# A change to a kernel

A Trainium2 kernel in raw Bass. Each change is traced through the code before it is run; then its result is given, and at the end why.

## The inputs

From the reference program:

~~~python
D_MODEL = 1024
BATCH = 1
SEQ = 256
DEPTH = 1
GLA_HEADS = 4
GLA_DK = 128
GLA_DV = 256
GLA_RANK = 16
GLA_TAU = 16.0
GLA_CHUNK = 64
GLA_QK = GLA_HEADS * GLA_DK
GLA_V = GLA_HEADS * GLA_DV
SGU_GROUPS = 8
SGU_CH = D_MODEL // SGU_GROUPS
SGU_W = SGU_GROUPS * SGU_CH
SGU_CHUNK = 128
PEER_HEADS = 8
PEER_NKEYS = 128
PEER_NEXP = PEER_NKEYS * PEER_NKEYS
PEER_DQ = 256
PEER_TOPK = 16
PEER_BLOCK = 128
EPS = 1e-6
IN_SIZES = (GLA_QK, GLA_QK, GLA_V, GLA_V, GLA_RANK, SGU_W, SGU_W, D_MODEL, D_MODEL)
IN_WIDTH = sum(IN_SIZES)
IN_SPLITS = [int(s) for s in np.cumsum(IN_SIZES)[:-1]]
DEPTH_2 = 2
GRID_W = 64
CTX_LEN = 256
ROPE_THETA = 10000.0
Q_BLOCK = 128
MLA_HEADS = 4
MLA_Q_RANK = 256
MLA_KV_RANK = 128
MLA_NOPE = 64
MLA_ROPE = 32
MLA_V = 64
DIFF_HEADS = 4
DIFF_QK = 32
DIFF_V = 2 * DIFF_QK
GQA_HEADS = 8
GQA_KV_HEADS = 2
GQA_DIM = 64
GQA_GROUP = GQA_HEADS // GQA_KV_HEADS
MIX_WIDTH = MLA_HEADS * MLA_V + DIFF_HEADS * DIFF_V + GQA_HEADS * GQA_DIM
def setup_inputs(seed=0):
    out = dict(first_inputs(seed))
    for name, value in second_inputs(seed + 1).items():
        if name != "x":
            out[name + "_2"] = value
    return out
def setup_inputs(seed=0):
    import zlib
    import numpy as np
    out = dict(_drawn_inputs(seed))
    spreads = {}
    factors = {'b_ada': 4.124,
     'norm1_w': 8.0,
     'w_alpha_up': 2.741,
     'b_alpha': 8.0,
     'gla_norm_w': 8.0,
     'sgu_ln_w': 8.0,
     'sgu_ln_b': 8.0,
     'sgu_b': 8.0,
     'norm2_w': 8.0,
     'peer_w_q': 8.0,
     'peer_keys1': 8.0,
     'peer_keys2': 8.0,
     'peer_down': 8.0,
     'peer_up': 8.0,
     'final_norm_w': 2.899,
     'g_attn_pre_2': 2.919,
     'g_mla_q_2': 8.0,
     'g_mla_kv_2': 6.572,
     'lambda_q2_2': 4.18,
     'lambda_k2_2': 7.059,
     'g_diff_sub_2': 24.616,
     'g_gqa_q_2': 8.0,
     'g_gqa_k_2': 8.0,
     'g_ffn_post_2': 2.893,
     'g_attn_post_2': 4.615,
     'lambda_q1_2': 8.0,
     'lambda_k1_2': 8.0}
    for name, (base, spread) in spreads.items():
        noise = np.random.default_rng([zlib.crc32(name.encode()), seed]).standard_normal(out[name].shape)
        drawn = base * np.exp(spread * noise) if base else spread * noise
        out[name] = __import__('jax').numpy.asarray(drawn.astype(out[name].dtype))
    for name, factor in factors.items():
        out[name] = (out[name] * factor).astype(out[name].dtype)
    return out
~~~

## The kernel

This version passes the check below. Parts that the changes do not touch are left out, as marked.

~~~python
import itertools
from contextlib import ExitStack
import numpy as np
import concourse.bass as bass
from concourse import mybir
ALU = mybir.AluOpType
ACT = mybir.ActivationFunctionType
AX = mybir.AxisListType
F32 = mybir.dt.float32
F32R = mybir.dt.float32r
U32 = mybir.dt.uint32
P = 128
# ... lines 13 to 18 left out
NSPL = 3
# ... lines 20 to 35 left out
for _name, _w in [("ident", 128), ("iota", 128), ("cosS", 32), ("sinS", 32), ("cosL", 64), ("sinL", 64), ("half", 20)]:
# ... lines 37 to 56 left out
    def at(self, *key):
        return self.known.get(key, ("start", 1)) if self.counting else self.known[key]
class Engine:
    def __init__(self, e, name, points):
        self.e, self.name, self.points = e, name, points
        self.stage, self.own, self.passed = "start", None, {}
    def wait_ge(self, *at):
        for p in at:
            if p is not None and self.passed.get(p[0], 0) < p[1]:
                self.passed[p[0]] = p[1]
                self.e.wait_ge(self.points.sem(p[0]), p[1])
# ... lines 68 to 191 left out
def make_plan():
# ... lines 193 to 195 left out
    last = ada_steps(l1, range(48))
# ... lines 197 to 276 left out
    side = weave(ffn_steps(0, 1), last[:24])
    plan += weave(out0[1:2] + out0[4:] + pre_steps(0, 0), side[:-14]) + side[-14:] + [("mods", 1, "a")]
    kv1 = qkv_steps(1, 1, False)
    ffn = weave(ffn_steps(0, 0)[:-3], last[24:]) + [("mods", 1, "f")]
# ... lines 281 to 293 left out
    return plan + out_steps(1, 0) + pre_steps(1, 0) + ffn_steps(1, 0) + [("done",)]
# ... lines 295 to 299 left out
ORDER, CHUNKS = [], {}
# ... lines 301 to 304 left out
IS_SPLIT = [k[0] not in ("ada", "ada2") for k in ORDER]
SPLITS = [n for n in range(len(ORDER)) if IS_SPLIT[n]]
SPLIT_NO = {n: k for k, n in enumerate(SPLITS)}
PASSED = list(itertools.accumulate(IS_SPLIT))
def lead(n):
    return min(SPLITS[min(PASSED[n] - 1 + LEAD, len(SPLITS) - 1)], n + NRAW) + 1 if PASSED[n] else n + LEAD + 1
def program(nc, dram, out_d, xs_d, as_d, vec_d, T):
    with ExitStack() as st:
# ... lines 313 to 318 left out
        SPL = sb("SPL", NSPL * 2048, F32R)
# ... lines 320 to 339 left out
        def source(key):
# ... lines 341 to 343 left out
            lo, hi = key[-1]
            return a[:, lo:hi]
        def width(n):
            return ORDER[n][-1][1] - ORDER[n][-1][0]
        def raw(n):
            return RAW[:, (n % NRAW) * 1024:(n % NRAW) * 1024 + width(n)]
        def split(n):
            z = (SPLIT_NO[n] % NSPL) * 2048
            return SPL[:, z:z + width(n)], SPL[:, z + 1024:z + 1024 + width(n)]
# ... lines 353 to 402 left out
        S = [room(1024) for _ in range(3)]
# ... lines 404 to 455 left out
        for l, s in ((0, 0), (0, 1), (1, 0), (1, 1)):
# ... lines 457 to 465 left out
            if (l, s) != (1, 1):
                q["QM3"], q["QD3"], q["QG3"] = q_views(l, s)
                W = 256 if s else 512
                for name, a, end in ROWS[(l, s)]:
# ... lines 470 to 474 left out
                    assert a <= end
# ... lines 476 to 486 left out
        def turned(l, s, n, i):
            q = QS[(l, s)]
            c = slice(i * P, (i + 1) * P)
# ... lines 490 to 509 left out
        def score_in(l, s, n):
            kind, h, i, u = UNITS[n]
            q, kv, c = QS[(l, s)], kv_of(l, s), slice(i * P, (i + 1) * P)
            if kind == 0:
                return q["QM3"][0:96, h, c], [v[0][0:96, h] for v in kv]
            if kind == 1:
                d = 2 * h + u
                r = slice(32 * (d % 4), 32 * (d % 4) + 32)
                return q["QD3"][r, d // 4, c], [v[1][r, d // 4] for v in kv]
            r = slice(64 * (h % 2), 64 * (h % 2) + 64)
# ... lines 520 to 565 left out
        def sync_program(e):
            sp = Engine(e, "sp", T)
            for n, key in enumerate(ORDER):
                if n >= NRAW:
                    if IS_SPLIT[n - NRAW]:
                        sp.wait_ge(T.at("hi", n - NRAW), T.at("lo", n - NRAW))
                    else:
                        sp.wait_ge(T.at("times", n - NRAW))
                e.dma_start(raw(n), source(key)).then_inc(*T.up(f"raw{n % NRAW}", 16, [("raw", n)]))
# ... lines 575 to 580 left out
        def gpsimd_program(e):
# ... lines 582 to 584 left out
            def power(out, a, n, *key):
                pool.wait_ge(T.at("rs_a", *key))
                e.tensor_tensor(out, a, con["half"][:, 0:n], ALU.pow).then_inc(*pool.up(("rs_p",) + key))
# ... lines 588 to 595 left out
            def sil2(l):
                if l == 0:
                    pool.wait_ge(T.at("full", ("g", 63)), T.at("kept", NA - 3), T.at("hl", ("peer", NA - 2)),
                                 T.at("hl", ("peer", NA - 1)))
# ... lines 600 to 646 left out
                pool.wait_ge(T.at("full", ("av", l, s, 5)) if k == "a" else T.at("scaled", ("op", l, s, 3)))
                row_of((l, s, k), QS[(l, s)]["gB"])
            def mod_rows(l, s):
                pool.wait_ge(T.at("full", ("av", l, 0, 5)))
                for n in ("A", "B"):
                    row_of((l, s, "f", n), NORM[(l, s, "f")][n + "r"])
            def c_in():
                pool.wait_ge(T.at("mul", ("peer", 99)), T.at("saved"))
                row_of("peer", gB2)
                load("x3", R[:, 0:2048], xs_d[:, :])
                load("xc", LX[1], dram["ctx"].rearrange("b (i p) d -> p (b i) d", p=P))
                load("srow", srow, dram["rows"][4096:4736].partition_broadcast(P))
                load("fn", fn, dram["rows"][3072:4096].partition_broadcast(P))
            def nT(t, i, k):
                if (i, k) == (1, 1) and t[2:] == ("a",):
                    l, s = t[:2]
                    q = QS[(l, s)]
                    pool.wait_ge(T.at("hT", t, 1), T.at("full", ("nT", t, 1, 1)))
                    load(f"wkvb{l}{s}", q["wkvb"], dram["wkvb"][l])
                    if q["wqb"] is not None:
                        load(f"wqb{l}{s}", q["wqb"], dram["wqb"][l])
            def scl(l, s, n):
                off = 56 if n == "k" else 62
                power(stat(off + 2, 2, s), stat(off, 2, s), 2, "scl", l, s, n)
            def gn_a(l, s):
                n = 2 * (10 - QS[(l, s)]["n0"])
                power(stat(88, n, s), stat(68, n, s), n, "gn", l, s)
            def an_a(l, s, k):
                power(stat(10, 2, s), stat(8, 2, s), 2, "an", l, s, k)
            def df_a(l, s):
                power(stat(144, 8, s), stat(136, 8, s), 8, "diff", l, s)
            steps = {"vt": turn_rows, "gB": gB, "AB": mod_rows, "sil": sil, "sil2": sil2, "norm_a": norm, "norm_k": norm, "mix_in": mix_in, "AT": at_, "ln": ln, "on": on,
                     "top_in": top_in, "c_in": c_in, "nT": nT, "scl": scl, "gn_a": gn_a,
                     "an_a": an_a, "df_a": df_a}
            for step in PLAN:
                pool.stage = STAGE.get(step[0], "layer")
                if step[0] in steps:
                    steps[step[0]](*step[1:])
        @block.scalar
        def scalar_program(e):
            act = Engine(e, "act", T)
            def A(out, in_, func, *points, bias=0.0, scale=1.0, accum=None):
                if accum is None:
                    ins = e.activation(out, in_, func, bias=bias, scale=scale)
                else:
                    ins = e.activation(out, in_, func, bias=bias, scale=scale, accum_out=accum)
                ins.then_inc(*act.up(*points))
            def split_hi(n):
                act.stage = "ring"
# ... lines 696 to 703 stand in the diff
                    A(junk, x3[:, i, :], ACT.Square, *(points if i else ()), accum=ss[:, i:i + 1])
            def spread(key, dst):
                act.wait_ge(T.at("full", key))
                A(dst, ps(*key), ACT.Copy, ("out", key), key)
            def turn_hi(key, Hs, i, k):
                act.wait_ge(T.at("full", key))
                A(Hs[0][:, 4 * k:4 * k + 4, i * P:(i + 1) * P], v2(ps(*key), 4), ACT.Copy, ("turned",) + key)
            def sil_():
                e.dma_start(crow, dram["rows"][4736:5760].partition_broadcast(P)).then_inc(*T.up("d_crow", 16, [("crow_in",)]))
                e.dma_start(cols[:, :], dram["cols"][:, :]).then_inc(*T.up("d_cols", 16, [("cols",)]))
                e.dma_start(cons[:, :], dram["cons"][:, :]).then_inc(*T.up("d_cons", 16, [("cons",)]))
                act.wait_ge(T.at("crow_in"))
                A(crow, crow, ACT.Silu, ("crow",))
            def sil3(l):
                act.wait_ge(T.at(f"crow2_{l}"))
                A(crow2, crow2, ACT.Silu, ("crow2", l))
            def norm_a(t):
                n = NORM[t]
                if t == "h2":
                    return
                act.wait_ge({"h1": T.at("x"), "fin": T.at("x2", 3), (0, 0, "a"): T.at("fin")}.get(t, T.at("xc")))
                junk = yb if n["ht"] is None else n["ht"][:, 0:1024]
                squares(n["x3"], ss_of(t)[0], junk, ("ss", t))
            def nT(t, i, k):
                n = NORM[t]
                if t in ROWNORM:
                    turn_hi(("nT", t, i, k), H[n["s"]], i, k)
                    return
                ht3, Hs = v2(n["ht"], 8), H[n["s"]]
                c = slice(i * P, (i + 1) * P)
                if k == 0:
                    key = ("nT", t, i, 0)
                    act.wait_ge(T.at("full", key), {"h1": T.at("A1"), "h2": T.at("A2")}.get(t) or T.at("mods", t[0], t[2]))
                    for m in range(4):
                        A(ht3[:, m, c], ps(*key)[:, m * P:(m + 1) * P], ACT.Identity, ("out", key),
                          scale=n["A"][:, m:m + 1], bias=n["B"][:, m:m + 1])
                else:
                    act.wait_ge(T.at("nT1", t, i), act.own)
                    A(Hs[0][:, :, c], ht3[:, :, c], ACT.Copy, ("hH", t, i))
            def mix_in():
                act.wait_ge(T.at("walr"))
                A(walr2[0], walr, ACT.Copy, ("walr_hi",))
            def qk(j):
                act.wait_ge(T.at("full", ("qk", j)))
                dst = (qT if j < 2 else kT)[:, (j % 2) * 512:(j % 2) * 512 + 512]
                A(dst, ps("qk", j), ACT.Copy, ("out", ("qk", j)))
            def decay(n):
                if n == 0:
# ... lines 752 to 777 left out
            def ktT_(i):
                act.wait_ge(T.at("full", ("ktT", i)))
                A(ktT[:, i * 512:(i + 1) * 512], ps("ktT", i), ACT.Copy, ("out", ("ktT", i)))
            def at_(i):
                act.wait_ge(T.at("full", ("AT", i)))
                A(AT[:, i * 512:(i + 1) * 512], ps("AT", i), ACT.Copy, ("out", ("AT", i)), ("AT", i))
# ... lines 784 to 800 left out
            def wq(h):
# ... lines 802 to 804 left out
                A(qh[h % 2], ps("wq", h), ACT.Copy, ("out", ("wq", h)))
            def sc(h):
                act.wait_ge(T.at("full", ("sc", h)))
                A(SC[:, h * 512:(h + 1) * 512], ps("sc", h), ACT.Copy, ("out", ("sc", h)))
# ... lines 809 to 813 left out
            def selT(i):
                key = ("selT", i)
                act.wait_ge(T.at("full", key))
                A(TMP[:, 2048:2816].rearrange("p (n t) -> p n t", n=3)[:, :, i * P:(i + 1) * P],
                  v2(ps(*key)[:, 0:384], 3), ACT.Copy, ("out", key), key)
            def g(n):
# ... lines 820 to 825 left out
                four = slice(4 * t4, 4 * t4 + 4)
                A(G3[0][:, :, four], src[:, 0:NE, :], ACT.Copy)
                A(G3[1][:, :, four], src[:, NE:P, :], ACT.Copy, ("out", key), ("G", t4))
            def hidden_hi(key):
                n = hidden[key]
                act.wait_ge(T.at("mul", key))
                if n >= 3:
                    act.wait_ge(T.at("second", hids[n - 3]))
                A(hid(key)[0], hid_act(key), ACT.Copy, ("hh", key))
            def hidden_free(key):
                n, slots = hidden[key], 4 if key[0] == "peer" else 3
                if n >= slots:
                    act.wait_ge(T.at("hl", hids[n - slots]))
# ... lines 839 to 861 left out
            def turn_rows(l):
                key, n = ("vt", l), turned_mod[l].shape[1]
                act.wait_ge(T.at("full", key))
                A(vec_at[l][0:n, :], ps(*key)[0:n, 0:P], ACT.Copy, ("out", key))
# ... lines 866 to 868 left out
                A(TMP[0:m, 2688:2816], ps(*key)[0:m, P:2 * P], ACT.Copy, ("out", key))
# ... lines 870 to 873 left out
            def pj(l, s, j):
# ... lines 875 to 877 left out
                if j == 7:
                    A(q["PM3"][:, :, 256:416], v2(ps(*key)[:, 0:320], 2), ACT.Copy, ("out", key))
                elif j == 0:
                    A(q["PM3"][:, :, 0:256], p2, ACT.Copy, ("out", key))
                elif j in (4, 5):
                    if (l, s) != (1, 1):
                        act.wait_ge(T.at("full", ("tr", l, s, "pd", 1)))
                    A(q["PG3"][:, :, (j - 4) * 256:(j - 3) * 256], p2, ACT.Copy, ("out", key))
                elif j == 6:
                    A(q["PG3"][:, :, 512:640], p2[:, :, 0:128], ACT.Copy)
                    A(q["VV3"][:, :, 512:640], p2[:, :, 128:256], ACT.Copy, ("out", key))
                elif j == 3:
                    A(q["VV3"][:, :, 256:512], p2, ACT.Copy, ("out", key))
                else:
                    if (l, s) == (1, 1):
                        act.wait_ge(T.at("kk", l, s))
                    A(q["PD3"][:, :, (j - 1) * 256:j * 256], p2, ACT.Copy, ("out", key))
# ... lines 895 to 908 left out
            def lr2(l, s, n, i):
                if n == "q":
                    key = ("lr2", l, s, n, i)
                    act.wait_ge(T.at("full", key), T.at("full", ("tr", l, s, "ka", 1)))
                    A(QS[(l, s)]["KA"][:, i * 384:(i + 1) * 384], ps(*key)[:, 0:384], ACT.Copy, ("out", key))
            def tr_(l, s, n, i):
# ... lines 915 to 917 left out
                for d, f, c, scale in dst:
                    A(d, v2(ps(*key)[0:rows, f * P:(f + c) * P], c), ACT.Copy, ("out", key), scale=scale)
# ... lines 920 to 927 left out
            def at(l, s, n):
                key, W = ("at", l, s, n), 256 if s else 512
                g, i = head_of(n), UNITS[n][2]
                act.wait_ge(T.at("full", key))
                if g >= 2:
                    act.wait_ge(T.at("pv", l, s, g - 2))
                A(weights_t(l, s, g)[:, :, i * P:(i + 1) * P], v2(ps(*key)[:, 0:W], W // P), ACT.Copy, ("out", key))
            def ao(l, s, p):
                key = ("av", l, s, p)
                act.wait_ge(T.at("full", key))
                A(H[s][0][:, block_of(p), :], ps(*key)[:, 0:256], ACT.Copy, ("turned",) + key)
            def ad(l, s, p):
                key = ("av", l, s, p)
                act.wait_ge(T.at("full", key))
                A(v2(QS[(l, s)]["Yf"], 2)[:, p + 2, :], ps(*key)[:, 0:256], ACT.Copy, ("out", key))
            def dT(l, s):
                key = ("dT", l, s)
                act.wait_ge(T.at("full", key))
                A(H[s][0][:, 2:4, :], v2(ps(*key), 2), ACT.Copy, ("turned",) + key)
# ... lines 947 to 963 left out
            def fs(l, s, j):
                key = (l, s, j)
                act.wait_ge(T.at("full", ("fs", l, s, j)))
                hidden_free(key)
                A(hid_act(key), ps("fs", l, s, j)[:, 0:256], ACT.Silu, ("silu",) + key)
            def fz(l, s, j):
                hidden_hi((l, s, j))
            def fo(l, s):
                for c in range(4):
                    key = ("fy", l, s, c)
                    act.wait_ge(T.at("full", key))
                    A(QS[(l, s)]["junk"][:, 512 * c:512 * c + 512], ps(*key), ACT.Square,
                      ("squared", key), ("an_s", l, s, "f"), accum=stat(40 + 4 * (c // 2) + c % 2, 1, s))
            steps = {"sil": sil_, "sil3": sil3, "norm_a": norm_a, "nT": nT, "mix_in": mix_in, "qk": qk, "decay": decay,
                     "v": project("v", vt, ACT.Copy), "sv": project("sv", sv, ACT.Gelu), "su": project("su", su, ACT.Gelu),
                     "r": gate_("r", ACT.Silu), "ga": gate_("ga", ACT.Sigmoid), "gb": gate_("gb", ACT.Sigmoid),
                     "ktT": ktT_, "AT": at_, "ln": ln, "o": o_, "gB1": gB1_, "mT": mT, "wq": wq, "sc": sc, "pick": pick,
                     "selT": selT, "g": g, "pe": pe_, "pl": pl, "ph": ph, "fz": fz, "pd": pd, "vt": turn_rows, "lam": lam, "pj": pj, "scl": scl, "lr1": lr1,
                     "lr2": lr2, "tr": tr_, "as": as_, "at": at, "ao": ao, "ad": ad, "dT": dT, "op": op, "x1": wout,
                     "an_b": an_b, "fs": fs, "fo": fo}
            done = 0
            def prepare(chunks, done):
                upto = min(max([done] + [lead(n) for n in chunks]), len(ORDER))
                for n in range(done, upto):
                    if IS_SPLIT[n]:
                        split_hi(n)
                return upto
            for step in PLAN:
                done = prepare(CHUNKS[step], done)
                act.stage = STAGE.get(step[0], "layer")
                if step[0] in steps:
                    steps[step[0]](*step[1:])
        @block.vector
        def vector_program(e):
            dve = Engine(e, "dve", T)
            def tt(out, a, b, op, *points):
                e.tensor_tensor(out, a, b, op).then_inc(*dve.up(*points))
            def ts(out, a, s1, s2, op0, op1, *points):
                if op1 is None:
                    e.tensor_scalar(out, a, s1, None, op0).then_inc(*dve.up(*points))
                else:
                    e.tensor_scalar(out, a, s1, s2, op0, op1).then_inc(*dve.up(*points))
            def stt(out, a, s, b, op0, op1, *points):
                e.scalar_tensor_tensor(out=out, in0=a, scalar=s, in1=b, op0=op0, op1=op1).then_inc(*dve.up(*points))
            def cp(out, a, *points):
                e.tensor_copy(out, a).then_inc(*dve.up(*points))
            def rsum(out, a, op, *points):
                e.tensor_reduce(out, a, AX.X, op).then_inc(*dve.up(*points))
# ... lines 1012 to 1019 stand in the diff
                row, sums = modulation(n)
                dve.wait_ge(T.at(*row), T.at("raw", n))
                for k, (c, total) in enumerate(sums):
                    last = k == len(sums) - 1
                    if not last:
                        dve.wait_ge(T.at("spare", doubles[-1]) if doubles else None)
                        doubles.append(n)
                    e.tensor_tensor_reduce(out=raw(n) if last else spare[n in in_ext], in0=raw(n), in1=c, scale=1.0, scalar=0.0,
                                           op0=ALU.mult, op1=ALU.add, accum_out=total).then_inc(*dve.up(("times" if last else "spare", n)))
            def mean_eps(ss, width, *key):
                ts(ss, ss, 1.0 / width, EPS, ALU.mult, ALU.add, ("rs_a",) + key)
            def newton(r, y, a, *key):
                dve.wait_ge(T.at("rs_p", *key))
                tt(y, r, r, ALU.mult)
                dve.wait_ge(dve.own)
                stt(y, y, -0.5, a, ALU.mult, ALU.mult)
                dve.wait_ge(dve.own)
                stt(r, y, 1.5, r, ALU.add, ALU.mult)
                dve.wait_ge(dve.own)
            def turn_lo(key, Hs, i, k, *points):
                c = slice(i * P, (i + 1) * P)
                dve.wait_ge(T.at("turned", *key))
                tt(Hs[1][:, 4 * k:4 * k + 4, c], v2(ps(*key), 4), Hs[0][:, 4 * k:4 * k + 4, c].bitcast(F32),
                   ALU.subtract, ("out", key), *points)
            def turning(x4, cs, sn, n, half, tmp):
                c = v2(cs, 2).unsqueeze(2).to_broadcast([P, 2, n, half])
                s = v2(sn, 2).unsqueeze(2).to_broadcast([P, 2, n, half])
                a4 = tmp[:, 0:2 * n * half].rearrange("p (i n d) -> p i n d", i=2, n=n)
                b4 = tmp[:, 640:640 + 2 * n * half].rearrange("p (i n d) -> p i n d", i=2, n=n)
                return c, s, a4, b4, x4[:, :, :, 0:half], x4[:, :, :, half:2 * half]
            def rope_a(*args):
                c, s, a4, b4, x1, x2 = turning(*args)
                dve.wait_ge(dve.own)
                tt(a4, x1, s, ALU.mult)
                tt(b4, x2, s, ALU.mult)
                dve.wait_ge(dve.own)
                tt(x1, x1, c, ALU.mult)
            def rope_b(x4, cs, sn, n, half, tmp, *points):
                c, s, a4, b4, x1, x2 = turning(x4, cs, sn, n, half, tmp)
                dve.wait_ge(dve.own)
                tt(x1, x1, b4, ALU.subtract)
                tt(x2, x2, c, ALU.mult)
                dve.wait_ge(dve.own)
                tt(x2, x2, a4, ALU.add, *points)
            def rope(x4, cs, sn, n, half, tmp, *points):
                rope_a(x4, cs, sn, n, half, tmp)
                rope_b(x4, cs, sn, n, half, tmp, *points)
            def top16(lists):
                first, dropped, second = [], [], []
# ... lines 1069 to 1077 left out
                for (vals, vo, io, work), at in zip(lists, dropped):
                    dve.wait_ge(at)
                    e.max(vo[:, 8:16], work).then_inc(*dve.up())
                    second.append(dve.own)
                for (vals, vo, io, work), at in zip(lists, second):
# ... lines 1083 to 1094 left out
            def mods_(l, part):
                bias = col["b_ada2b" if l else "b_ada2a"]
                blocks = slice(0, 16) if part == "a" else slice(16, 48)
# ... lines 1098 to 1141 left out
            def nT(t, i, k):
# ... lines 1143 to 1149 left out
                c = slice(i * P, (i + 1) * P)
                dve.wait_ge(T.at("full", key), {"h1": T.at("A1"), "h2": T.at("A2")}.get(t) or T.at("mods", t[0], t[2]))
                for m in range(4):
                    ts(ht3[:, 4 + m, c], ps(*key)[:, m * P:(m + 1) * P], n["A"][:, 4 + m:5 + m], n["B"][:, 4 + m:5 + m],
                       ALU.mult, ALU.add, ("nT1", t, i), ("out", key))
                if i == 1:
                    for n in range(2):
                        c = slice(n * P, (n + 1) * P)
                        dve.wait_ge(T.at("hH", t, n), dve.own)
                        tt(Hs[1][:, :, c], ht3[:, :, c], Hs[0][:, :, c].bitcast(F32), ALU.subtract, ("hT", t, n))
            def mix_in():
                dve.wait_ge(T.at("walr_hi"))
                tt(walr2[1], walr, walr2[0].bitcast(F32), ALU.subtract, ("walr_lo",))
# ... lines 1163 to 1173 left out
            def decay(n):
# ... lines 1175 to 1180 left out
                elif n == 2:
                    dve.wait_ge(T.at("dec_e", 1))
                    stt(la, z, 0.0, eA, ALU.min, ALU.subtract)
                    dve.wait_ge(dve.own, T.at("msk"))
                    for h in range(4):
                        s = slice(h * 256, (h + 1) * 256)
                        e.tensor_tensor_scan(Gc[:, s], msk, la[:, s], 0.0, ALU.mult, ALU.add).then_inc(*dve.up(("G",)))
                elif n == 3:
                    dve.wait_ge(dve.own)
                    tt(la.rearrange("p (c t) -> p c t", t=64), G16[:, :, 63:64].to_broadcast([P, 16, 64]), G16,
                       ALU.subtract, ("dG",))
# ... lines 1192 to 1239 left out
            def on():
# ... lines 1241 to 1245 left out
                for n in range(8):
                    s = slice(n * 256, (n + 1) * 256)
                    hs = slice((n % 4) * 256, (n % 4) * 256 + 256)
# ... lines 1249 to 1269 left out
            def wout(j):
                key, cs = ("wout", j), slice(j * 256, (j + 1) * 256)
# ... lines 1272 to 1276 left out
            def t16(h, half):
                s = SC[:, h * 512:(h + 1) * 512]
                dve.wait_ge(T.at("out", ("sc", h)))
                top16([(s[:, n * P:(n + 1) * P], V5[:, n // 2, n % 2, h, :], I5[:, n // 2, n % 2, h, :],
                        SC2[:, n * P:(n + 1) * P]) for n in range(2 * half, 2 * half + 2)])
# ... lines 1282 to 1295 left out
            def pick(i, q):
# ... lines 1297 to 1300 left out
                if q < 2:
# ... lines 1302 to 1310 left out
                    if s == 0:
                        tv3 = v2(t["tv"], 8)
                        tt(gt3, tv3, tv3[:, :, 0:1].to_broadcast([P, 8, 16]), ALU.subtract, ("gt0", i))
# ... lines 1314 to 1326 left out
            def oh_(n):
# ... lines 1328 to 1330 left out
                for m in range(2):
                    s, t = (n % 3) * 512 + m * P, slice(2 * n + m, 2 * n + m + 1)
                    ts(TMP[:, s:s + P], iota, i1T[:, t], gateT[:, t], ALU.is_equal, ALU.mult)
                    ts(TMP[:, s + 256:s + 256 + P], iota, i2T[:, t], None, ALU.is_equal, None, ("one", n))
            def hidden_lo(key):
                hi, lo = hid(key)
                dve.wait_ge(T.at("hh", key))
                tt(lo, hid_act(key), hi.bitcast(F32), ALU.subtract, ("hl", key))
# ... lines 1339 to 1345 left out
            def lam():
# ... lines 1347 to 1353 left out
                for l in range(2):
                    e2, lm, g = stat(18 + 4 * l, 2, 1), lamc[:, l:l + 1], srow[:, 320 * l:320 * l + 64]
                    dve.wait_ge(T.at("lam1", l))
                    tt(lm, e2[:, 1:2], e2[:, 0:1], ALU.subtract)
                    dve.wait_ge(dve.own)
                    ts(lm, lm, LAM_INIT[l], None, ALU.subtract, None)
                    ts(g, g, 1.0 - LAM_INIT[l], None, ALU.mult, None, ("lam",))
            def peer_out():
                for c in range(4):
                    i, h = c // 2, c % 2
                    s, key = slice(h * 512, (h + 1) * 512), ("py", c)
# ... lines 1365 to 1458 left out
            def ao(l, s, p):
                key = ("av", l, s, p)
                dve.wait_ge(T.at("turned", *key))
                tt(H[s][1][:, block_of(p), :], ps(*key)[:, 0:256], H[s][0][:, block_of(p), :].bitcast(F32), ALU.subtract,
# ... lines 1463 to 1484 left out
            def dT(l, s):
                key = ("dT", l, s)
                dve.wait_ge(T.at("turned", *key))
                tt(H[s][1][:, 2:4, :], v2(ps(*key), 2), H[s][0][:, 2:4, :].bitcast(F32), ALU.subtract, ("out", key))
# ... lines 1489 to 1491 left out
            def scale(l, s, j):
                key, c = ("op", l, s, j), slice(j * 256, (j + 1) * 256)
# ... lines 1494 to 1519 left out
            def fo(l, s, last=False):
                for c in (3,) if last else range(3):
                    key, h = ("fy", l, s, c), slice(512 * (c % 2), 512 * (c % 2) + 512)
# ... lines 1523 to 1526 left out
                     "on": on, "sgu": sgu, "r": gate_("r", o), "ga": gate_("ga", o), "gb": gate_("gb", su),
                     "merge": merge, "mT": mT, "x1": wout, "t16": t16, "IF": if_, "cand": cand, "top2": top2,
                     "pick": pick, "oh": oh_, "pm": pm, "ph": ph, "fz": fz, "lam": lam, "peer_out": peer_out, "scl": scl, "lr2": lr2,
                     "kpe": kpe, "gn_a": gn_a, "gn_b": gn_b, "gn_c": gn_c, "gn_d": gn_d, "qpe": qpe, "rd": rd, "as": as_, "nm": nm, "ao": ao, "df_a": df_a, "df_b": df_b, "dT": dT, "op": op,
                     "an_a": an_a, "an_b": an_b, "fs": fs, "fo": fo}
            done = 0
            def prepare(chunks, done):
                upto = min(max([done] + [lead(n) for n in chunks]), len(ORDER))
                for n in range(done, upto):
                    if IS_SPLIT[n]:
                        split_lo(n)
                    else:
                        times_c(n)
                return upto
            for step in PLAN:
                now = CHUNKS[step]
                if step[0] == "ada" and now[0] < SPLITS[0]:
                    now = [min(now[0], SPLITS[0] - LEAD - 1)]
                if step[0] == "pe":
                    now = CHUNKS[("pe", step[1], 0)] if step[2] == 2 else []
                done = prepare(now, done)
                dve.stage = STAGE.get(step[0], "layer")
                if step[0] in steps:
                    steps[step[0]](*step[1:])
        @block.tensor
        def tensor_program(e):
            pe = Engine(e, "pe", T)
            held, turn = {}, {}
            def take(key, rotation):
                n = turn.get(rotation, 0)
                turn[rotation] = n + 1
                b = rotation[n % len(rotation)]
                if b in held:
                    pe.wait_ge(*([T.at("squared", held[b]), T.at("scaled", held[b])] if held[b][0] == "fy" else
                                 [T.at("out", held[b])]))
                held[b], T.bank[key] = key, b
                return bk[b][:, :]
            def mm(out, lhsT, rhs, start, stop, *points):
                ins = e.matmul(out, lhsT, rhs, start=start, stop=stop, skip_group_check=True)
                if points:
                    ins.then_inc(*pe.up(*points))
            def warm(b, *step):
                for _ in range(WARM.get(step, 0)):
                    mm(b, ident, cons[:, 0:256], True, True)
            def blocks(b, srcs, rows, *points):
                for n, a in enumerate(srcs):
                    ins = e.transpose(b[0:rows, n * P:(n + 1) * P], a, ident)
                    if n == len(srcs) - 1:
                        ins.then_inc(*pe.up(*points))
# ... lines 1576 to 1599 stand in the diff
                pe.wait_ge(*points)
                for k in range(4):
                    c = 4 * key[-1] + k
                    mm(b[:, k * P:(k + 1) * P], gcol[:, c:c + 1].to_broadcast([P, P]), ident, True, True,
                       *((("full", key),) if k == 3 else ()))
            def columns(key, src, rotation, *points):
                b = take(key, rotation)
                warm(b[:, 0:256], *key)
                pe.wait_ge(*points)
                k0 = 4 * key[-1]
                blocks(b, [src[:, (k0 + k) * P:(k0 + k + 1) * P] for k in range(4)], P, ("full", key))
            MIX, GATE, EARLY = (0, 1, 2, 3, 4, 5), (2, 3, 4, 5), (6, 7)
            PROJ = {(0, 1): (6, 7), (0, 0): (5, 7), (1, 0): (4, 7), (1, 1): (6, 7)}
            SCORE = {(0, 1): (0, 1, 2), (0, 0): (0, 1, 2, 3, 4), (1, 0): (0, 1, 2, 3, 5)}
            VALUE = {(0, 1): (3, 4), (0, 0): (6, 7), (1, 0): (6, 7)}
            REST = {(0, 1): (0, 1, 2), (0, 0): (6, 7), (1, 0): (5, 6, 7)}
            def nT(t, i, k):
                pe.wait_ge(T.at("cons"))
                if t == "h1" and (i, k) == (0, 0):
                    pe.wait_ge(T.at("times", 9))
                if t in ("h1", "h2"):
                    rotation = MIX
                elif t == (1, 0, "a"):
                    rotation = (0, 1, 2, 3)
                elif t == (0, 0, "a"):
                    rotation = (5, 6, 7)
                else:
                    rotation = (PROJ if t[2] == "a" else REST)[t[:2]]
                columns(("nT", t, i, k), v2(NORM[t]["xn"], 2)[:, i, :], rotation, T.at("xn", t, i))
            def alr():
                b = take(("alr",), MIX)
                warm(b[:, 0:256], "alr")
                pe.wait_ge(T.at("walr_lo"), T.at("hT", "h1", 1))
                for k in range(8):
                    for q, (x, y) in enumerate(pairs([w[:, 16 * k:16 * k + 16] for w in walr2], [h[:, k, :] for h in H[0]])):
                        last = k == 7 and q == 2
                        mm(b[0:16, 0:256], x, y, k == 0 and q == 0, last, *((("full", ("alr",)),) if last else ()))
            def qk(j):
                b = take(("qk", j), MIX)
                for n, m in enumerate(CHUNKS[("qk", j)]):
                    feat(m, b[:, n * 256:(n + 1) * 256], H[0], *((("full", ("qk", j)),) if n == 1 else ()))
            def z_():
                pe.wait_ge(T.at("wau"), T.at("out", ("alr",)))
                for j in range(2):
                    b = take(("z", j), MIX)
                    for i in range(2):
                        h = 2 * j + i
                        mm(b[:, i * 256:i * 256 + 256], wau[0:16, h * P:(h + 1) * P], alrT[0:16, :], True, True,
                           *((("full", ("z", j)),) if i == 1 else ()))
# ... lines 1649 to 1657 left out
            def at_(i):
                b = take(("AT", i), MIX)
                pe.wait_ge(T.at("qd"))
                for h in range(4):
                    s = slice(h * 256 + i * P, h * 256 + (i + 1) * P)
                    mm(b[:, h * P:(h + 1) * P], ki[:, s], qd[:, s], True, True,
                       *((("full", ("AT", i)),) if h == 3 else ()))
            def S_(c, j):
                b = take(("S", c, j), MIX)
                rows = slice(64 * (c % 2), 64 * (c % 2) + 64)
                pe.wait_ge(T.at("out", ("ktT", c // 2)), T.at("out", ("v", 3)))
                for i in range(2):
                    h = 2 * j + i
                    mm(b[:, i * 256:(i + 1) * 256], ktT4[rows, c // 2, h, :], vt3[rows, c // 2, h * 256:(h + 1) * 256],
                       True, True, *((("full", ("S", c, j)),) if i == 1 else ()))
            def o_(i, j):
# ... lines 1674 to 1676 left out
                for m in range(2):
                    h = 2 * j + m
                    oc = slice(m * 256, (m + 1) * 256)
                    mm(b[:, oc], AT[:, i * 512 + h * P:i * 512 + (h + 1) * P], vt3[:, i, h * 256:(h + 1) * 256], True, False)
                    for c in (2 * i, 2 * i + 1):
                        if c == 0:
                            continue
                        r = slice(64 * (c % 2), 64 * (c % 2) + 64)
                        mm(b[r, oc], qd[:, h * 256 + c * 64:h * 256 + c * 64 + 64], S[c - 1][:, h * 256:(h + 1) * 256],
                           False, c % 2 == 1, *((("full", key),) if c % 2 == 1 and m == 1 else ()))
            def sgu(i, j):
                key = ("sgu", i, j)
                b = take(key, MIX)
                pe.wait_ge(T.at("sgw0"), T.at("ln2"))
                for m in range(4):
                    g = 4 * j + m
                    mm(b[:, m * P:(m + 1) * P], sgw[:, g * P:(g + 1) * P], sv3[:, i, g * P:(g + 1) * P], True, True,
                       *((("full", key),) if m == 3 else ()))
            def gB1_(h):
                spread(("gB1", h), MOD[:, 16:24], MIX, T.at("A2"))
            def mT(i, k):
                columns(("mT", i, k), v2(o, 2)[:, i, :], MIX, T.at("m", 2 * k + 1))
            def wout(j, c):
                b = take(("wout", j), MIX) if c == 0 else ps("wout", j)
                pe.wait_ge(T.at("out", ("mT", 1, c)))
                tok(("wout", j), b, MT, 256, {c: CHUNKS[("wo", j, c)][0]})
            def wq(h):
                b = take(("wq", h), MIX)
                warm(b[:, 0:256], "wq", h)
                pe.wait_ge(T.at("hT", "h2", 1))
                for n, m in enumerate(CHUNKS[("wq", h)]):
                    feat(m, b[:, n * 256:(n + 1) * 256], H[0], *((("full", ("wq", h)),) if n == 1 else ()))
            def sc(h):
                key, q = ("sc", h), qh[h % 2]
                b = take(key, MIX)
                pe.wait_ge(T.at("out", ("wq", h)), T.at("keys"))
                for i in range(2):
                    for s in range(2):
                        mm(b[:, (i * 2 + s) * P:(i * 2 + s + 1) * P], q[:, s * 256 + i * P:s * 256 + (i + 1) * P],
                           keys[:, s * P:(s + 1) * P], True, True, *((("full", key),) if i == 1 and s == 1 else ()))
            def selT(i):
                key, t = ("selT", i), TOP[i]
                b = take(key, MIX)
                warm(b[:, 0:256], *key)
                pe.wait_ge(T.at("pick", i))
                blocks(b, [t["gt"], t["side"][0]["res"], t["side"][1]["res"]], P, ("full", key))
            def g(n):
                key = ("g", n // 2)
                b = ps(*key) if n % 2 else take(key, GATE)
                o1 = v2(TMP[:, (n % 3) * 512:(n % 3) * 512 + 256], 2)
                o2 = v2(TMP[:, (n % 3) * 512 + 256:(n % 3) * 512 + 512], 2)
                pe.wait_ge(T.at("one", n))
                for m in range(2):
                    q = 2 * (n % 2) + m
                    done = [("ohs", n)] + [("full", key)] * (n % 2)
# ... lines 1732 to 1746 stand in the diff
                feat(CHUNKS[("pe", j, 0)][0], b[:, 0:256], H[0], ("full", ("pe", j)), ks=range(2 * q, 2 * q + 2))
            def pd(j):
                b = take(("pd", j), (4, 5))
                feat(CHUNKS[("pd", j)][0], b[:, 0:256], H[0], ("full", ("pd", j)))
            def pu(j):
                if j == SEQ[0]:
                    for c in range(4):
                        take(("py", c), (c,))
                second_product(("peer", j), CHUNKS[("pu", j)][0], [ps("py", c) for c in range(4)], j == SEQ[0], j == P - 1,
                               ("py",))
            def turn_rows(l):
                b = take(("vt", l), MIX if l == "peer" else PROJ[(l, 0)])
                if l == "peer":
                    pe.wait_ge(T.at("A2"))
                    e.transpose(b[0:8, 0:P], turned_mod[l], ident).then_inc(*pe.up(("full", ("vt", l))))
                    return
                pe.wait_ge(T.at("mods", l, "f"))
                e.transpose(b[0:turned_mod[l].shape[1], 0:P], turned_mod[l], ident)
                e.transpose(b[0:turned_ab[l].shape[1], P:2 * P], turned_ab[l], ident).then_inc(*pe.up(("full", ("vt", l))))
            def pj(l, s, j):
                key = ("pj", l, s, j)
                b = take(key, PROJ[(l, s)])
                warm(b[:, 0:256], *key)
                pe.wait_ge(T.at("hT", (l, s, "a"), 1))
                tok(key, b, H[s], 160 if j == 7 else 256)
            def lr1(l, s, n):
                kc, src3 = low(l, s, n)[:2]
                key, w = ("lr1", l, s, n), kc * P
                b = take(key, PROJ[(l, s)])
                pe.wait_ge(T.at("scl", l, s, n))
                for i in range(2):
                    src = QS[(l, s)]["aT"][:, 512 + i * w:512 + (i + 1) * w] if n == "k" else src3[:, i, :]
                    for k in range(kc):
                        ins = e.transpose(b[:, k * 256 + i * P:k * 256 + (i + 1) * P], src[:, k * P:(k + 1) * P], ident)
                        if i == 1 and k == kc - 1:
                            ins.then_inc(*pe.up(("full", key)))
            def lr2(l, s, n, i):
                kc, _, _, wb, w = low(l, s, n)
                key = ("lr2", l, s, n, i)
                aT3 = v2(QS[(l, s)]["aT"][:, 0:kc * 256], kc)
                b = take(key, PROJ[(l, s)])
                warm(b[:, 0:256], *key)
                pe.wait_ge(T.at("out", ("lr1", l, s, n)), T.at(("wkvb" if n == "k" else "wqb") + f"{l}{s}"))
                for k in range(kc):
                    mm(b[:, 0:w], aT3[:, k, i * P:(i + 1) * P], v2(wb, kc)[:, k, :], k == 0, k == kc - 1,
                       *((("full", key),) if k == kc - 1 else ()))
            def tr_(l, s, n, i):
                key = ("tr", l, s, n, i)
# ... lines 1795 to 1799 left out
            def as_(l, s, n):
# ... lines 1801 to 1808 left out
                last = 0 if s else 1
                for k in range(last + 1):
                    for b, m in zip(banks, units):
                        qa, ks = score_in(l, s, m)
                        mm(b[:, k * 256:(k + 1) * 256], qa, ks[k], True, True, *((("full", ("as", l, s, m)),) if k == last else ()))
            def at(l, s, n):
                key = ("at", l, s, n)
                b = take(key, SCORE[(l, s)])
                warm(b[:, 0:256], *key)
                pe.wait_ge(T.at("nm", l, s, n))
                blocks(b, [row(l, s, n)[:, k * P:(k + 1) * P] for k in range(2 if s else 4)], P, ("full", key))
            def av(l, s, g):
                vals, pt, last = value_in(l, s, g), weights_t(l, s, g), 1 if s else 3
# ... lines 1822 to 1828 left out
                r = slice(64 * (g % 2), 64 * (g % 2) + 64)
                for k, v in enumerate(vals):
                    done = [("pv", l, s, g)] + [("full", key)] * (g % 2)
                    mm(b[r, 0:256], v, pt[:, k, :], k == 0, k == last, *(done if k == last else ()))
# ... lines 1833 to 1869 left out
def constants():
# ... lines 1871 to 1882 left out
    c[:, CONS["half"][0]:CONS["half"][0] + 20] = -0.5
# ... lines 1884 to 1950 left out
    points = Points()
    make(points)
    points.counting = False
# ... lines 1954 to 1956 left out
~~~

## The check

Each version is built for the chip and then run in the instruction-level simulator with its race detector on. The run must end, and the outputs must be finite and agree with the reference within bounds. A version can fail by a data race, a semaphore race, a deadlock, NaN or inf, wrong values, a read of memory that it has not written, or a refusal by the build. The simulator fills memory that was never written with NaN and refuses most reads of bytes that still belong to an earlier tile. The race detector takes semaphore waits and drains, with what follows from them, as order. Queue order serves between TensorE's matmuls and transposes, except in the row-tile case below; on another engine it does not order a compute instruction's write after an earlier compute instruction's read, whatever the distance. It also counts as data races, when nothing orders them, two engines on one PSUM bank and 32-partition quadrant, reads included; two matmuls from different row tiles of one tiling mode into one bank and quadrant; and two Pool instructions in which different Q7 cores both read or both write the same 16 partitions, the cores being counted from each operand's start partition. A wait on an engine's compute instruction covers its earlier compute instructions. Most reads of SBUF or PSUM bytes last written under another tensor's name are refused, padding included.

## Change 1, to the kernel above

~~~diff
--- before.py
+++ after.py
@@ -696,8 +696,13 @@
                 act.wait_ge(T.at("raw", n))
                 k = SPLIT_NO[n]
                 if k >= NSPL:
+                    gone = SPLITS[k - NSPL]
+                    act.wait_ge(T.at("used0" if width(gone) == width(n) else "used", gone))
+                w = width(n) // 2
+                A(split(n)[0][:, 0:w], raw(n)[:, 0:w], ACT.Copy, ("hi0", n))
+                if k >= NSPL:
                     act.wait_ge(T.at("used", SPLITS[k - NSPL]))
-                A(split(n)[0], raw(n), ACT.Copy, ("hi", n))
+                A(split(n)[0][:, w:2 * w], raw(n)[:, w:2 * w], ACT.Copy, ("hi", n))
             def squares(x3, ss, junk, *points):
                 for i in range(2):
                     act.wait_ge(act.own)
@@ -1012,8 +1017,11 @@
             def split_lo(n):
                 hi, lo = split(n)
                 dve.stage = "ring"
-                dve.wait_ge(T.at("hi", n))
-                tt(lo, raw(n), hi.bitcast(F32), ALU.subtract, ("lo", n))
+                w = width(n) // 2
+                for half in range(2):
+                    c = slice(half * w, (half + 1) * w)
+                    dve.wait_ge(T.at("hi" if half else "hi0", n))
+                    tt(lo[:, c], raw(n)[:, c], hi[:, c].bitcast(F32), ALU.subtract, ("lo" if half else "lo0", n))
             doubles = []
             def times_c(n):
                 dve.stage = "ring"
@@ -1576,24 +1584,25 @@
             def tok(key, b, Hs, n, chunks=None):
                 for c, m in (chunks or dict(enumerate(CHUNKS[key]))).items():
                     hi, lo = split(m)
-                    pe.wait_ge(T.at("hi", m), T.at("lo", m))
                     w = (v2(hi, 4), v2(lo, 4))
-                    for i in range(2):
-                        for k in range(4):
+                    for half in range(2):
+                        pe.wait_ge(*[T.at(p + "0" * (half == 0), m) for p in ("hi", "lo")])
+                        for i, k in [(i, 2 * half + k) for i in range(2) for k in range(2)]:
                             hs = [h[:, 4 * c + k, i * P:(i + 1) * P] for h in Hs]
                             for q, (x, y) in enumerate(pairs(hs, [v[:, k, :] for v in w])):
-                                last = i == 1 and k == 3 and q == 2
-                                done = [("used", m)] + [("full", key)] * (c == 1)
+                                last = i == 1 and k in (1, 3) and q == 2
+                                done = [("used" if half else "used0", m)] + [("full", key)] * (c == 1 and half == 1)
                                 mm(b[:, i * n:(i + 1) * n], x, y, c == 0 and i == 0 and k == 0 and q == 0,
                                    c == 1 and k == 3 and q == 2, *(done if last else ()))
             def feat(m, out, Hs, *points, ks=range(8)):
                 hi, lo = split(m)
-                pe.wait_ge(T.at("hi", m), T.at("lo", m))
                 w = (v2(hi, 8), v2(lo, 8))
                 for k in ks:
+                    pe.wait_ge(*[T.at(n + "0" * (k < 4), m) for n in ("hi", "lo")])
                     for q, (x, y) in enumerate(pairs([v[:, k, :] for v in w], [h[:, k, :] for h in Hs])):
-                        last = k == 7 and q == 2
-                        mm(out, x, y, k == 0 and q == 0, last, *((("used", m),) + points if last else ()))
+                        last, half = k == 7 and q == 2, k == 3 and q == 2
+                        mm(out, x, y, k == 0 and q == 0, last,
+                           *((("used", m),) + points if last else (("used0", m),) if half else ()))
             def spread(key, gcol, rotation, *points):
                 b = take(key, rotation)
                 warm(b[:, 0:256], *key)
@@ -1732,15 +1741,16 @@
                     mm(b[:, q * P:(q + 1) * P], o1[:, m, :], o2[:, m, :], True, True, *(done if m == 1 else ()))
             def second_product(key, m, banks, first, last, whole):
                 hi, lo = split(m)
-                pe.wait_ge(T.at("hh", key), T.at("hl", key), T.at("hi", m), T.at("lo", m))
+                pe.wait_ge(T.at("hh", key), T.at("hl", key))
                 for i in range(2):
                     for h in range(2):
+                        pe.wait_ge(*[T.at(n + "0" * (h == 0), m) for n in ("hi", "lo")])
                         xs = [x[:, i * P:(i + 1) * P] for x in hid(key)]
                         ys = [y[:, h * 512:(h + 1) * 512] for y in (hi, lo)]
                         for q, (x, y) in enumerate(pairs(xs, ys)):
                             end = i == 1 and h == 1 and q == 2
                             points = [("full", whole + (2 * i + h,))] * (last and q == 2)
-                            points += [("used", m), ("second", key)] * end
+                            points += [("used", m), ("second", key)] * end + [("used0", m)] * (i == 1 and h == 0 and q == 2)
                             mm(banks[2 * i + h], x, y, first and q == 0, last and q == 2, *points)
             def pe_(j, q):
                 b = take(("pe", j), EARLY) if q == 0 else ps("pe", j)
~~~

### Trace

1. Hunks in order.
 - `split_hi`: one ScalarE copy RAW→SPL becomes two column halves, points `hi0` and `hi`. The first waits for `used0` or `used` of the slot's previous chunk, the second for `used`.
 - `split_lo`: one VectorE subtract becomes two, points `lo0` and `lo`.
 - `tok`: loop order becomes half, i, k; waits are per half; new point `used0`.
 - `feat`: waits per k; `used0` at k == 3.
 - `second_product`: hi/lo waits move inside the h loop; `used0` at i == 1, h == 0.
 No buffer, bank or shape is added.

2. Do the halves match what each consumer calls the first half? `w = width(n) // 2`.
 - `tok` with n = 256: `v2(hi, 4)` gives blocks of 256, k = 0,1 cover columns 0–511, and w = 512.
 - `tok` with n = 160 (`pj`, j == 7): four blocks of 160 make 640; k = 0,1 cover 0–319, and w = 320.
 - `feat`: eight blocks of 128, k < 4 is 0–511.
 - `second_product`: `y[:, h * 512:(h + 1) * 512]`, h = 0 is 0–511.
 All agree, and the lo view at z+1024 is cut the same way.

3. The `tok` loop by hand. Half 0: (i,k) = (0,0),(0,1),(1,0),(1,1). Half 1: (0,2),(0,3),(1,2),(1,3). `last = i == 1 and k in (1, 3) and q == 2` hits (1,1) and (1,3). At (1,1), `done` is `used0` alone, because `* (c == 1 and half == 1)` is zero. At (1,3) it is `used`, plus `full` when c == 1. So `used0` follows every read of the first half, `used` every read of both, and `full` is on the last matmul of all.

4. Does interleaving the two column groups of one bank break accumulation? The start flag needs c, i, k and q all zero, so it fires once per bank. The Trainium skill's PSUM page says a second `first_mm` in the same bank and quadrant would clear the other group's bits; there is none here. Columns n..2n−1 are first written at (1,0) with bits left clear by that one start, so they are overwritten; (0,2) then finds its own bits set and adds. Each i still sees k = 0,1,2,3, so every sum is taken in the old order. The stop condition still falls on k == 3, q == 2, c == 1 for each i. With `wout`, c = 0 and c = 1 come in separate calls on the same bank, and the start needs c == 0.

5. `feat`: the expression parses as last → `used` plus points, else half → `used0`, else nothing. For a full range, k = 0 waits on `hi0` and `lo0`, k = 4 on `hi` and `lo`, and the k = 5..7 waits are skipped by `passed`. In `pe_`, ks = range(2q, 2q+2): q = 0 takes k 0,1; q = 1 takes k 2,3 and gives `used0`; q = 2 waits on `hi`, `lo`; q = 3 gives `used`. Both points are thus recorded once.

6. `second_product`: order (0,0),(0,1),(1,0),(1,1). The wait at (0,1) asks for `hi`, `lo`; the later h == 0 wait is already passed. `used0` at (1,0), q = 2 comes after both reads of the first half, and `used` at (1,1). At (1,0), a `full` may share the same matmul: two points on one increment, as the old `used` and `second` pair were passed.

7. Write after read in SPL. With NSPL = 3, split number 3 reuses slot 0 of number 0. `hi0` of 3 writes hi 0–511 after `used0` of 0, which covers PE's hi reads there. Could VectorE still be reading old hi[0:512] for `lo0` of 0? PE waited on `lo0` of 0 before the matmuls that end in `used0`, so that read is finished. `lo0` of 3 waits on `hi0` of 3, which carries `used0` of 0, so PE's old lo first-half reads are done too. The second halves follow the same chain through `used`, `hi` and `lo`.

8. What if the widths differ, for instance 640 then 1024? The new first half 0–511 then overlaps the old second half 320–639. The line `"used0" if width(gone) == width(n) else "used"` takes the full release. Going back from 1024 to 640 takes `used` too. Bytes of an older occupant beyond the narrow one were released by its own `used`, which the narrow one's second copy waited for. The suspicion closes there.

9. RAW reuse: `sp.wait_ge(T.at("hi", n - NRAW), T.at("lo", n - NRAW))` names the second-half points. Those are the later instruction on each engine, and a wait covers earlier ones, so both half reads are finished before the DMA overwrites.

10. Could the early wait deadlock? ScalarE's final wait in `split_hi` is still `used` of the same chunk; `used0` is reached by PE no later than `used`. In `tok` and `feat`, `used0` itself needs only `hi0` and `lo0` of that chunk; in `second_product` it comes after the wait for `hi` and `lo` too, and neither of these waits for that chunk's own `used0`. PE now asks less before its first matmuls and the same before the last. VectorE's second subtract waits on `hi` as before, its first on an earlier point. No edge leads back, and `prepare` is untouched.

11. Names and semaphore values. `T.at` looks up `used0` for every split chunk followed by an equal width; `tok`, `feat` and `second_product` each emit it. The tensor code for `fs`, `op` and `fy` is left out in part, so a consumer that bypasses these helpers cannot be excluded, but none is printed. The comprehension names `n` and `p` do not leak into the functions' own `n`. `Points.up` is left out; each new point passes through the same engine's `up`, and the waits use recorded values, so the added increments shift counts consistently.

12. Operand legality: the copies and subtracts stay on SBUF, 128 partitions, starts at 0, w, z and z+1024, all multiples of 4 bytes. The subtract's two inputs both start at partition 0, so the two-quadrant hang that the Trainium skill's VectorE page describes is not met.

13. Weighing: accumulation order is unchanged and each half is guarded by its own fill and release points. The riskiest new access is the early `hi0` copy into a slot whose second half PE may still read; the width test on `used0` closes it, with `lo0` chained behind `hi0`. What remains is the unseen consumers. The forecast is a pass.

Verdict before the run: it passes the check (chance of passing: 91 in 100).

### Result

The version passed the check. It also gave the right result on a Trainium2 chip.

## Why change 1 passed

A near version failed with a data race:

~~~text
RaceCondition: Single-core race (core 0)
WRITE(SPL) without proper synchronization with prior op READ(SPL) which is DVE instruction #2181, but this WRITE is only synchronized with DVE instructions through #2180.
Prior Instruction I-10907 : DVE TensorTensor wait:S[act_ring]>=686 out=[dt.float32r@SPL_set+1344:[[6144, 128], [1, 320]]] in=[dt.float32@RAW_set+2368:[[4096, 128], [1, 320]], dt.float32@SPL_set+320:[[6144, 128], [1, 320]]] op=AluOpType.subtract  update:S[dve_ring]++1
[cut]
~~~

From that version to this one:

~~~diff
--- before.py
+++ after.py
@@ -697,5 +697,6 @@
                 k = SPLIT_NO[n]
                 if k >= NSPL:
-                    act.wait_ge(T.at("used0", SPLITS[k - NSPL]))
+                    gone = SPLITS[k - NSPL]
+                    act.wait_ge(T.at("used0" if width(gone) == width(n) else "used", gone))
                 w = width(n) // 2
                 A(split(n)[0][:, 0:w], raw(n)[:, 0:w], ACT.Copy, ("hi0", n))
~~~

The weakest place is the early first-half copy `A(split(n)[0][:, 0:w], raw(n)[:, 0:w], ACT.Copy, ("hi0", n))`. In `tok` and `feat`, `used0` of the slot's previous chunk proves that TensorE and, through its `lo0` wait, VectorE are done with the first half only. That suffices where both chunks cut the slot at the same column.

The line that keeps it right is `act.wait_ge(T.at("used0" if width(gone) == width(n) else "used", gone))`. `used` comes after waits on both `hi` and `lo`, so every read of the old chunk is finished.

The near version waited on `used0` always. Its message shows VectorE instruction #2181 reading SPL at 320 for 320 columns: the second-half subtract of a 640-wide chunk in slot 0, writing lo at 1344 = 1024 + 320. The write was ordered only through #2180, likely the matching `lo0` subtract. The writer is cut from the message; it is likely ScalarE's first half of a 1024-wide successor, columns 0–511, overlapping 320–511. The rule comes from the message: a compute instruction's write needs synchronization after another engine's earlier read of the same bytes.

The trace in hindsight. The forecast was right. Step 8 decided it: it took widths 640 then 1024, found that the new first half 0–511 reaches into the old second half 320–639, and closed it with the width test. Those columns fit the near version's message, although the reader caught there is VectorE's second subtract; step 8 names no reader, and step 7 treats VectorE only for equal halves. Step 11 rested on left-out lines: `Points.up` and the unprinted tensor consumers of the ring. The pass settles both doubts for this program: the build resolved the points, and the run ended without a race. Step 4's interleaved accumulation is borne out by right values in the simulator and on the chip.

To carry over. When a ring slot is released by halves, check successive chunks of different width: the new first half can reach into the old second half, so the early release is enough only where the new first half stays inside the old first half. Include the engine that derives the second copy among the readers.
